# A change to a kernel

A Trainium2 kernel in Tile for eight cores. Each change is traced through the code before it is run; then its result is given, and at the end why.

## The inputs

From the reference program:

~~~python
D_MODEL = 2048
BATCH = 1
SEQ = 256
DEPTH = 1
HEAD_DIM = 128
DIFF_HEADS = D_MODEL // 512
DIFF_V_DIM = 2 * HEAD_DIM
FOX_HEADS = D_MODEL // 256
Q_BLOCK = 128
ROPE_THETA = 10000.0
N_GROUPS = 4
EXPERTS_PER_GROUP = 8
N_EXPERTS = N_GROUPS * EXPERTS_PER_GROUP
TOP_K = 2
EXPERT_FF = D_MODEL // 4
MOE_BLOCK = 128
LN_EPS = 1e-5
DEEPNORM_ALPHA = (2 * DEPTH) ** 0.25
DEEPNORM_BETA = (8 * DEPTH) ** -0.25
DIFF_QK_COLS = DIFF_HEADS * 2 * HEAD_DIM
DIFF_V_COLS = DIFF_HEADS * DIFF_V_DIM
FOX_QK_COLS = FOX_HEADS * HEAD_DIM
FOX_V_COLS = FOX_HEADS * HEAD_DIM
GATE_COLS = 2 * D_MODEL
IN_SIZES = (DIFF_QK_COLS, DIFF_QK_COLS, DIFF_V_COLS, FOX_QK_COLS, FOX_QK_COLS, FOX_V_COLS, FOX_HEADS, GATE_COLS)
IN_COLS = sum(IN_SIZES)
IN_SPLITS = tuple(np.cumsum(IN_SIZES)[:-1].tolist())
VALUE_SEGMENTS = (2, 5)
kernel_name = "hybrid_diffattn_fox_hmoe_deepnorm"
~~~

The reference program's inputs, by name, type and shape, before any split over the cores:

~~~text
x: bfloat16 [1, 256, 2048]
w_in: bfloat16 [1, 2048, 10248]
b_forget: bfloat16 [1, 8]
lam_q1: bfloat16 [1, 128]
lam_k1: bfloat16 [1, 128]
lam_q2: bfloat16 [1, 128]
lam_k2: bfloat16 [1, 128]
diff_norm_g: bfloat16 [1, 4, 256]
w_proj_diff: bfloat16 [1, 1024, 2048]
w_proj_fox: bfloat16 [1, 1024, 2048]
w_out: bfloat16 [1, 2048, 2048]
ln1_g: bfloat16 [1, 2048]
ln1_b: bfloat16 [1, 2048]
w_router_group: bfloat16 [1, 2048, 4]
b_router_group: bfloat16 [1, 4]
w_router_expert: bfloat16 [1, 4, 2048, 8]
b_router_expert: bfloat16 [1, 4, 8]
w_gate: bfloat16 [1, 32, 2048, 512]
w_up: bfloat16 [1, 32, 2048, 512]
w_down: bfloat16 [1, 32, 512, 2048]
ln2_g: bfloat16 [1, 2048]
ln2_b: bfloat16 [1, 2048]
~~~

## The kernel

This version passes the check below.

~~~python
import math
import numpy as np
import ml_dtypes
from concourse import mybir, bass
BF = mybir.dt.bfloat16
F32 = mybir.dt.float32
FP = mybir.dt.float16
U32 = mybir.dt.uint32
I32 = mybir.dt.int32
AX = ("core_a", "core_b", "hbm")
AF = mybir.ActivationFunctionType
OP = mybir.AluOpType
XL = mybir.AxisListType
ALL = [list(range(8))]
ALPHA = 2.0 ** 0.25
LAM_INIT = 0.8 - 0.6 * math.exp(0.0)
EPS = 1e-5
SCALE = 128 ** -0.5
CAP = 64
LIM = 64
def input_shard_spec():
    return {
        "w_gate": (None, AX, None, None),
        "w_up": (None, AX, None, None),
        "w_down": (None, AX, None, None),
        "w_proj_diff": (None, None, AX),
        "w_proj_fox": (None, None, AX),
        "w_out": (None, AX, None),
    }
def _tables():
    bf = ml_dtypes.bfloat16
    inv = 10000.0 ** (-np.arange(0, 128, 2, dtype=np.float32) / 128.0)
    ang = np.arange(256, dtype=np.float32)[:, None] * inv[None, :]
    cos = np.concatenate([np.cos(ang), np.cos(ang)], 1).T
    sin = np.concatenate([np.sin(ang), np.sin(ang)], 1).T
    rope = np.zeros((2, 128, 2, 256), np.float32)
    rope[0, :, 0], rope[0, :, 1] = cos, sin
    rope[1, :, 0], rope[1, :, 1] = 1.0, 0.0
    i = np.arange(128)
    ident = np.eye(128, dtype=np.float32)
    strict = (i[:, None] < i[None, :]).astype(np.float32)
    e16 = np.zeros((128, 16), np.float32)
    e16[i, i % 16] = 1.0
    blk = np.stack([i < 64, i >= 64], 1) * 0.25
    s16 = np.zeros((128, 4, 128), np.float32)
    for k in range(4):
        for r in range(128):
            s16[k * 4 + (r // 16) % 4, k, r] = 1.0
    iota = np.broadcast_to(np.arange(1, 65, dtype=np.float32)[None], (128, 64))
    iota8 = np.broadcast_to(np.arange(8, dtype=np.float32)[None], (128, 8))
    ch = np.concatenate([ident, strict, e16, blk, iota, iota8], 1).astype(np.float16)
    s16 = s16[0:16].reshape(16, 512).astype(bf)
    return rope.astype(np.float16), ch, s16
def kernel(tc, ins, outs):
    nc = tc.nc
    V, S, G, PE, SP = nc.vector, nc.scalar, nc.gpsimd, nc.tensor, nc.sync
    rope_np, ch_np, s16_np = _tables()
    rope_d = nc.inline_tensor(rope_np, name="rope_tab")
    ch_d = nc.inline_tensor(ch_np, name="ch_tab")
    s16_d = nc.inline_tensor(s16_np, name="s16_tab")
    md_np = np.zeros((2, 128, 4), np.float32)
    md_np[0, :, 0] = 1.0
    md_np[1, :, 1] = 1.0
    md_d = nc.inline_tensor(md_np, name="md_tab")
    from contextlib import ExitStack
    es2 = ExitStack()
    with ExitStack() as es:
        es.enter_context(tc.manual_schedule(engines={
            mybir.EngineType.PE, mybir.EngineType.DVE, mybir.EngineType.Activation, mybir.EngineType.SP, mybir.EngineType.Pool}))
        cst = es.enter_context(tc.sbuf_pool(name="cst", bufs=1))
        wp = es.enter_context(tc.sbuf_pool(name="wp", bufs=1))
        big = es.enter_context(tc.sbuf_pool(name="big", bufs=1))
        ps = es.enter_context(tc.psum_pool(name="ps", bufs=8))
        NW = 16
        S_preload = nc.scalar.preload_act_table_set
        DEPTH = 4
        issued = []
        smalls = []
        def spdma(out, in_, throttle=True):
            d = SP.dma_start(out=out, in_=in_)
            if throttle:
                if len(issued) >= DEPTH:
                    tc.add_manual_dep(d.ins, issued[-DEPTH].ins.name,
                                      mybir.DependencyInfo(mybir.DependencyClass.Sync, mybir.DependencyReason.DATA),
                                      reason="bounded prefetch queue")
                issued.append(d)
                if smalls:
                    o, i_ = smalls.pop(0)
                    SP.dma_start(out=o, in_=i_)
            return d
        def W(shape, name, dt=BF):
            return wp.tile(shape, dt, name=name, tag="w", bufs=NW)
        def C(shape, dt, name):
            return cst.tile(shape, dt, name=name)
        def T(shape, dt, name):
            return cst.tile(shape, dt, name=name, tag="t2k", bufs=8)
        def P(shape, dt=F32, name="pb"):
            t = ps.tile([128, 512], F32, name=name, tag="b", bufs=8)
            ap = t[:] if dt == F32 else t[:].bitcast(dt)
            return ap
        x = ins["x"][0]
        w_in = ins["w_in"][0].rearrange("(j p) c -> p j c", p=128)
        nc.scalar.preload_act_table_set("natural_log_exp_and_others")
        ch = C([128, 346], FP, "ch")
        S.dma_start(out=ch[:], in_=ch_d[:])
        identh, strict = ch[:, 0:128], ch[:, 128:256]
        e16, blk = ch[:, 256:272], ch[:, 272:274]
        identb = C([128, 128], BF, "identb")
        V.tensor_copy(identb[:], identh)
        ident = identb[:]
        x_sb = W([128, 2, 2048], "x_sb")
        for hh in range(2):
            for b in range(2):
                spdma(x_sb[:, b, hh * 1024:(hh + 1) * 1024], x[b * 128:(b + 1) * 128, hh * 1024:(hh + 1) * 1024])
        pid = SP.partition_id()
        pida = S.partition_id()
        wf = C([128, 16, 2], BF, "wf")
        S.dma_start(out=wf[:], in_=w_in[:, :, bass.ds((pida % 4) * 2 + 6144, 2)])
        rope = big.tile([128, 2, 256], FP, name="rope", tag="C", bufs=1)
        S.dma_start(out=rope[:], in_=rope_d[bass.ds(pida // 4, 1)].rearrange("o p a t -> p (o a) t"))
        s16t = C([16, 512], BF, "s16t")
        S.dma_start(out=s16t[:], in_=s16_d[:])
        s16 = s16t[:].rearrange("p (k r) -> p k r", k=4)
        def Cap(shape, dt, name):
            return C(shape, dt, name)[:]
        rotm, selz = Cap([128, 128], FP, "rotm"), Cap([128, 240], FP, "selz")
        blkf = Cap([128, 2], F32, "blkf")
        mask, ones_b, ones_h = Cap([128, 128], BF, "mask"), Cap([128, 128], BF, "ones_b"), Cap([128, 128], FP, "ones_h")
        tri2, same4, nsame4 = Cap([128, 256], F32, "tri2"), Cap([128, 128], F32, "same4"), Cap([128, 128], F32, "nsame4")
        ident_f, epsc = Cap([128, 128], F32, "ident_f"), Cap([128, 4], F32, "epsc")
        iota_f = Cap([128, 72], F32, "iota_f")
        ones_f, iota1, iota8 = tri2[:, 128:256], iota_f[:, 0:64], iota_f[:, 64:72]
        def derive_tables():
            V.tensor_scalar(rotm[:, 0:64], identh[:, 64:128], -1.0, None, OP.mult)
            V.tensor_copy(rotm[:, 64:128], identh[:, 0:64])
            V.memset(ones_b, 1.0)
            V.memset(ones_h, 1.0)
            V.memset(tri2[:, 128:256], 1.0)
            V.memset(epsc, 0.0)
            V.memset(epsc[:, 1:2], EPS)
            V.tensor_scalar(mask, strict, -1e30, None, OP.mult)
            V.tensor_tensor(tri2[:, 0:128], strict, identh, OP.add)
            V.tensor_copy(blkf, blk)
            for k in range(2):
                V.tensor_scalar(same4[:, k * 64:(k + 1) * 64].rearrange("p (a c) -> p a c", a=4),
                                e16.unsqueeze(1).to_broadcast([128, 4, 16]), blkf[:, k:k + 1], None, OP.mult)
            V.tensor_scalar(nsame4, same4, -1.0, None, OP.mult)
            V.memset(selz, 0.0)
            V.tensor_copy(selz[:, 112:128], e16)
            V.tensor_copy(ident_f, identh)
            V.tensor_copy(iota_f, ch[:, 274:346])
        base = pid * 256 + (pid // 4) * 2048
        wsec = {}
        def wload(nm, off, bb):
            t = W([128, 16, 256], "w" + nm)
            for hh in range(4):
                spdma(t[:, hh * 4:(hh + 1) * 4, :], w_in[:, hh * 4:(hh + 1) * 4, bass.ds(bb + off, 256)])
            wsec[nm] = t
        md = C([128, 4], F32, "md")
        bfg = C([128, 2], BF, "bfg")
        lamv = T([1, 4, 128], BF, "lamv")
        dng = C([128, 2], BF, "dng")
        xown = C([128, 512], BF, "xown")
        lnp = C([16, 512], BF, "lnp")
        wrb = big.tile([64, 32 * 76], BF, name="wrb", tag="B", bufs=1)
        wrr = wrb[:, 0:128].rearrange("p (j g) -> p j g", g=4)
        wre = wrb[:, 128:1152].rearrange("p (g j e) -> p g j e", g=4, j=32)
        br = C([1, 40], BF, "br")
        V.memset(br[:, 4:8], -3e38)
        sm_ = smalls.append
        sm_((md[:], md_d[bass.ds(pid // 4, 1)].rearrange("o p a -> p (o a)")))
        sm_((bfg[:], ins["b_forget"][:, bass.ds((pid % 4) * 2, 2)].to_broadcast([128, 2])))
        for k, nm in enumerate(("lam_q1", "lam_k1", "lam_q2", "lam_k2")):
            sm_((lamv[:, k, :], ins[nm][:, :]))
        sm_((dng[:], ins["diff_norm_g"][0][bass.ds(pid % 4, 1)].rearrange("o (e p) -> p (o e)", p=128)))
        sm_((wrr, ins["w_router_group"][0].rearrange("(p j) g -> p j g", j=32)))
        for g in range(4):
            sm_((wre[:, g], ins["w_router_expert"][0, g].rearrange("(p j) e -> p j e", j=32)))
        for k, nm in enumerate(("ln1_g", "ln1_b", "ln2_g", "ln2_b")):
            sm_((lnp[k * 4:(k + 1) * 4, :], ins[nm].rearrange("o (q f) -> (o q) f", q=4)))
        for b in range(2):
            sm_((xown[b * 64:(b + 1) * 64, :], x[bass.ds(pid * 16 + b * 128, 16), :].rearrange("p (q f) -> q p f", q=4)))
        sm_((br[:, 0:4], ins["b_router_group"][:, :]))
        sm_((br[:, 8:40], ins["b_router_expert"][:, :, :].rearrange("o g e -> o (g e)")))
        gbase = pid * 256
        wload("k", 1024, base)
        wload("q", 0, base)
        wload("v", 2048, base)
        wload("g0", 6152, gbase)
        wload("g1", 8200, gbase)
        wg2 = [wsec["g0"], wsec["g1"]]
        wpj = W([128, 2, 8, 256], "wpj")
        for k, nm in enumerate(("w_proj_diff", "w_proj_fox")):
            for hh in range(2):
                spdma(wpj[:, k, hh * 4:hh * 4 + 4], ins[nm][0].rearrange("(j p) c -> p j c", p=128)[:, hh * 4:hh * 4 + 4, :])
        wout = W([128, 2, 2048], "wout")
        for hh in range(2):
            for k in range(2):
                spdma(wout[:, k, hh * 1024:(hh + 1) * 1024],
                      ins["w_out"][0, k * 128:(k + 1) * 128, hh * 1024:(hh + 1) * 1024])
        xT = W([128, 16, 256], "xT")
        for jj in range(4):
            tp = P(None, BF, "tp").rearrange("p (j t) -> p j t", j=4)
            for j4 in range(4):
                for b in range(2):
                    j = jj * 4 + j4
                    PE.transpose(tp[:, j4, b * 128:(b + 1) * 128], x_sb[:, b, j * 128:(j + 1) * 128], ident)
            (V.tensor_copy if jj % 2 == 0 else S.copy)(xT[:, jj * 4:(jj + 1) * 4, :], tp)
        derive_tables()
        qk = {}
        pqs = {}
        def proj_qk(nm):
            pq = P(None, F32, "pq").rearrange("p (h t) -> p h t", h=2)
            for h in range(2):
                for j in range(16):
                    PE.matmul(pq[:, h, :], wsec[nm][:, j, h * 128:(h + 1) * 128], xT[:, j, :],
                              start=j == 0, stop=j == 15)
            raw = T([128, 2, 256], FP, "raw" + nm)
            S.copy(raw[:], pq)
            t1 = T([128, 2, 256], F32, "t1" + nm)
            V.tensor_tensor(t1[:], pq, rope[:, 0:1, :].to_broadcast([128, 2, 256]), OP.mult)
            pqs[nm] = (raw, t1)
        def rope_qk(nm):
            raw, t1 = pqs[nm]
            pr = P(None, F32, "pr").rearrange("p (h t) -> p h t", h=2)
            PE.matmul(pr, rotm, raw[:], start=True, stop=True)
            t2 = T([128, 2, 256], F32, "t2" + nm)
            V.tensor_tensor(t2[:], pr, rope[:, 1:2, :].to_broadcast([128, 2, 256]), OP.mult)
            r = C([128, 2, 256], FP, "r" + nm)
            V.tensor_tensor(r[:], t1[:], t2[:], OP.add)
            qk[nm] = r
        proj_qk("k")
        pf = P(None, F32, "pf")
        for b in range(2):
            for j in range(16):
                PE.matmul(pf[:, b * 2:b * 2 + 2], xT[:, j, b * 128:(b + 1) * 128], wf[:, j, :],
                          start=j == 0, stop=j == 15)
        rope_qk("k")
        z = C([128, 4], F32, "zf")
        V.tensor_tensor(z[:].rearrange("p (b h) -> p b h", b=2), pf[:, 0:4].rearrange("p (b h) -> p b h", b=2),
                        bfg[:].unsqueeze(1).to_broadcast([128, 2, 2]), OP.add)
        za = C([128, 4], F32, "za")
        S.activation(za[:], z[:], AF.Abs)
        S.activation(za[:], za[:], AF.Exp, scale=-1.0)
        S.activation(za[:], za[:], AF.Ln, bias=1.0)
        nl = C([128, 4], F32, "nl")
        V.scalar_tensor_tensor(nl[:], z[:], 0.0, za[:], OP.min, OP.subtract)
        V.tensor_scalar(nl[:], nl[:], -1.0 / SCALE, md[:, 1:2], OP.mult, OP.mult)
        nlb = T([128, 4, 128], F32, "nlb")
        V.tensor_copy(nlb[:], nl[:].unsqueeze(2).to_broadcast([128, 4, 128]))
        proj_qk("q")
        lp = T([1, 2, 128], F32, "lp")
        ls = C([1, 8], F32, "ls")
        V.tensor_tensor(lp[:, 0, :], lamv[:, 0, :], lamv[:, 1, :], OP.mult)
        V.tensor_tensor(lp[:, 1, :], lamv[:, 2, :], lamv[:, 3, :], OP.mult)
        V.tensor_reduce(ls[:, 0:2], lp[:], XL.X, OP.add)
        S.activation(ls[:, 2:4], ls[:, 0:2], AF.Exp)
        V.tensor_tensor(ls[:, 4:5], ls[:, 3:4], ls[:, 2:3], OP.subtract)
        V.tensor_scalar(ls[:, 4:5], ls[:, 4:5], -LAM_INIT, None, OP.add)
        pv = P(None, F32, "pv").rearrange("p (b e) -> p b e", b=2)
        v_sb = C([128, 2, 256], FP, "v_sb")
        for b in range(2):
            for j in range(16):
                PE.matmul(pv[:, b, :], xT[:, j, b * 128:(b + 1) * 128], wsec["v"][:, j, :],
                          start=j == 0, stop=j == 15)
            if b == 0:
                rope_qk("q")
        plm = P(None, F32, "plm")
        PE.matmul(plm[:, 0:1], ones_f[0:1, :], ls[:, 4:5], start=True, stop=True)
        sc = C([128, 8], F32, "sc")
        V.tensor_copy(sc[:, 0:1], plm[:, 0:1])
        V.tensor_tensor(sc[:, 1:2], sc[:, 0:1], md[:, 0:1], OP.mult)
        V.tensor_tensor(sc[:, 2:3], sc[:, 1:2], md[:, 1:2], OP.add)
        gm = C([128, 2], F32, "gm")
        V.tensor_scalar(gm[:], dng[:], 1.0 - LAM_INIT, md[:, 0:1], OP.mult, OP.mult)
        V.tensor_scalar(gm[:], gm[:], md[:, 1:2], None, OP.add)
        mdh = C([128, 1], F32, "mdh")
        V.tensor_scalar(mdh[:], md[:, 0:1], -0.5, None, OP.mult)
        S.copy(v_sb[:], pv)
        pgs = {}
        def gate(k, c):
            if c == 0:
                pgs[k] = P(None, F32, "pg").rearrange("p (c t) -> p c t", c=2)
            for j in range(16):
                PE.matmul(pgs[k][:, c, :], wg2[k][:, j, c * 128:(c + 1) * 128], xT[:, j, :], start=j == 0, stop=j == 15)
        AT = [C([128, 2, 256], FP, f"AT{m}") for m in range(2)]
        sps = {}
        for i in range(2):
            n = 128 * (i + 1)
            for h in range(2):
                sp_ = P(None, F32, "sp")
                PE.matmul(sp_[:, 0:n], qk["q"][:, h, i * 128:(i + 1) * 128], qk["k"][:, h, 0:n], start=True, stop=False)
                PE.matmul(sp_[:, 0:n], nlb[:, h, :], tri2[:, 0:n], start=False, stop=False)
                if i == 1:
                    PE.matmul(sp_[:, 128:256], nlb[:, 2 + h, :], tri2[:, 0:128], start=False, stop=False)
                PE.matmul(sp_[:, n - 128:n], ident, mask, start=False, stop=True)
                sps[i, h] = sp_
        gate(0, 0)
        aa, prob, rs = {}, {}, {}
        mxs = {}
        for i in range(2):
            n = 128 * (i + 1)
            for h in range(2):
                sp_ = sps[i, h]
                mx = C([128, 2], F32, f"mx{i}{h}")
                mxs[i, h] = mx
                V.tensor_reduce(mx[:, 0:1], sp_[:, 0:n], XL.X, OP.max)
                V.tensor_scalar(mx[:, 0:1], mx[:, 0:1], -SCALE, None, OP.mult)
                pr_ = big.tile([128, n], F32, name=f"prob{i}{h}", tag="Y", bufs=4)
                S.activation(pr_[:], sp_[:, 0:n], AF.Exp, bias=mx[:, 0:1], scale=SCALE, accum_out=mx[:, 1:2])
                prob[i, h] = pr_
        for i in range(2):
            n = 128 * (i + 1)
            for h in range(2):
                ri = C([128, 1], F32, f"ri{i}{h}")
                V.reciprocal(ri[:], mxs[i, h][:, 1:2])
                rs[i, h] = ri
            cc_ = C([128, 3], F32, f"cc{i}")
            V.tensor_tensor(cc_[:, 0:1], rs[i, 1][:], sc[:, 1:2], OP.mult)
            V.tensor_tensor(cc_[:, 1:2], rs[i, 1][:], sc[:, 2:3], OP.mult)
            V.tensor_tensor(cc_[:, 2:3], rs[i, 0][:], md[:, 0:1], OP.mult)
            for m in range(2):
                tmp = T([128, n], F32, f"tmp{i}{m}")
                S.mul(tmp[:], prob[i, 1][:], cc_[:, m:m + 1])
                a = T([128, n], FP, f"a{i}{m}")
                V.scalar_tensor_tensor(a[:], prob[i, 0][:], rs[i, 0][:] if m == 0 else cc_[:, 2:3], tmp[:], OP.mult, OP.add)
                aa[i, m] = a
        gate(0, 1)
        for i in range(2):
            n = 128 * (i + 1)
            for m in range(2):
                tpa = P(None, FP, "tpa")
                for kt in range(i + 1):
                    PE.transpose(tpa[:, kt * 128:(kt + 1) * 128], aa[i, m][:, kt * 128:(kt + 1) * 128], identh)
                (S.copy if m == 0 else V.tensor_copy)(AT[m][:, 0:i + 1, i * 128:(i + 1) * 128],
                                                      tpa[:, 0:n].rearrange("p (k q) -> p k q", q=128))
        po = P(None, F32, "po").rearrange("p (e q) -> p e q", e=2)
        for m in range(2):
            PE.matmul(po[:, m, :], v_sb[:, 0, m * 128:(m + 1) * 128], AT[m][:, 0, :], start=True, stop=False)
            PE.matmul(po[:, m, 128:256], v_sb[:, 1, m * 128:(m + 1) * 128], AT[m][:, 1, 128:256], start=False, stop=True)
        sq = T([128, 2, 256], BF, "sq")
        S.activation(sq[:], po, AF.Square)
        wrc = wrb[:, 1152:2432].rearrange("p (j c) -> p j c", c=40)
        V.memset(wrc[:, :, 4:8], 0.0)
        V.tensor_copy(wrc[:, :, 0:4], wrr)
        V.tensor_copy(wrc[:, :, 8:40].rearrange("p j (g e) -> p j g e", g=4), wre.rearrange("p g j e -> p j g e"))
        pws = []
        for hh in range(2):
            pw = P(None, BF, "pw").rearrange("p (j r) -> p j r", j=16)
            for j in range(16):
                PE.transpose(pw[0:40, j, :], wrc[:, hh * 16 + j, :], ident[0:64, 0:64])
            pws.append(pw)
        pss = P(None, F32, "pss")
        for m in range(2):
            PE.matmul(pss[:, 0:256], ones_b, sq[:, m, :], start=m == 0, stop=m == 1)
        rr = T([128, 256], F32, "rr")
        epst = C([128, 1], F32, "epst")
        V.memset(epst[:], EPS)
        S.activation(rr[:], pss[:, 0:256], AF.Ln, bias=epst[:], scale=1.0 / 256)
        S.activation(rr[:], rr[:], AF.Exp, scale=mdh[:])
        gate(1, 0)
        gate(1, 1)
        oT = C([128, 2, 256], FP, "oT")
        for m in range(2):
            V.scalar_tensor_tensor(oT[:, m, :], po[:, m, :], gm[:, m:m + 1], rr[:], OP.mult, OP.mult)
        oA = big.tile([128, 8, 512], FP, name="oA", tag="A", bufs=1)
        rcv = big.tile([128, 2, 2048], FP, name="rcv", tag="C", bufs=1)
        cc1 = es2.enter_context(tc.collective(replica_groups=ALL, shared_outs=[oA[:], rcv[:]], sems=3))
        inc1 = cc1.remote_dma_broadcast_einops(oA[:], oT[:].rearrange("p e t -> p (e t)"), remote_sem=cc1.sems[0], repeat="R p f -> S p R f")
        cc1.wait_inc(cc1.sems[0], inc1, acquire=[oA[:]])
        wrT = W([40, 64, 32], "wrT")
        S_preload("silu_and_others")
        sg = [T([128, 2, 256], F32, f"sg{k}") for k in range(2)]
        S.activation(sg[0][:], pgs[0], AF.Tanh, scale=0.5)
        S.activation(sg[1][:], pgs[1], AF.Tanh, scale=0.5)
        S_preload("exp_and_others")
        for hh in range(2):
            V.tensor_copy(wrT[:, :, hh * 16:(hh + 1) * 16], pws[hh][0:40].rearrange("p j r -> p r j"))
        pw2 = P(None, BF, "pw2")[:, 0:640].rearrange("p (j c) -> p j c", j=16)
        wrTf = wrT[:].rearrange("c p j -> c (p j)")
        gb = C([128, 4, 512], BF, "gb")
        pgb = [P(None, F32, "pgb") for k in range(2)]
        for k in range(2):
            PE.matmul(pgb[k], s16[:, k, :], lnp[:], start=True, stop=True)
        for j in range(16):
            PE.transpose(pw2[:, j, :], wrTf[:, j * 128:(j + 1) * 128], ident[0:40, 0:40])
        for k in range(2):
            V.tensor_scalar(sg[k][:], sg[k][:], 0.5, 0.5, OP.mult, OP.add)
        S.copy(gb[:, 0, :], pgb[0])
        S.copy(gb[:, 1, :], pgb[1])
        wr = C([128, 16, 40], BF, "wr")
        V.tensor_copy(wr[:], pw2)
        pgb = [P(None, F32, "pgb") for k in range(2)]
        for k in range(2):
            PE.matmul(pgb[k], s16[:, 2 + k, :], lnp[:], start=True, stop=True)
            S.copy(gb[:, 2 + k, :], pgb[k])
        def pe_fill(n):
            pd = P(None, F32, "pd")
            for k in range(n):
                PE.matmul(pd, ident, xT[:, 0:2, :].rearrange("p a b -> p (a b)"), start=True, stop=True)
        mT = T([128, 2, 256], FP, "mT")
        pus = [P(None, F32, "pu").rearrange("p (c t) -> p c t", c=2) for k in range(2)]
        for c in range(2):
            for k in range(2):
                for j in range(8):
                    r, e = k * 4 + j // 2, j % 2
                    PE.matmul(pus[k][:, c, :], wpj[:, k, j, c * 128:(c + 1) * 128], oA[:, r, e * 256:(e + 1) * 256],
                              start=j == 0, stop=j == 7)
                V.tensor_tensor(sg[k][:, c], sg[k][:, c], pus[k][:, c], OP.mult)
            V.tensor_tensor(mT[:, c], sg[0][:, c], sg[1][:, c], OP.add)
        pin = big.tile([128, 2, 2048], FP, name="pin", tag="B", bufs=1)
        incs = []
        for b in range(2):
            pms = [P(None, F32, "pm") for n in range(4)]
            for k in range(2):
                for n in range(4):
                    PE.matmul(pms[n], mT[:, k, b * 128:(b + 1) * 128], wout[:, k, n * 512:(n + 1) * 512],
                              start=k == 0, stop=k == 1)
            for n in range(4):
                (V.tensor_copy if n % 2 == 0 else S.copy)(pin[:, b, n * 512:(n + 1) * 512], pms[n])
            incs.append(cc1.remote_dma_broadcast_einops(rcv[:, b], pin[:, b], remote_sem=cc1.sems[1 + b],
                                                        rearrange="R (S p) f -> S (R p) f"))
        xa = T([128, 512], F32, "xa")
        V.tensor_scalar(xa[:], xown[:], ALPHA, None, OP.mult)
        py1 = P(None, F32, "py1")
        PE.matmul(py1, ident_f, xa[:], start=True, stop=False)
        pe_fill(8)
        for b in range(2):
            cc1.wait_inc(cc1.sems[1 + b], incs[b], acquire=[rcv[:, b]])
        es2.close()
        nhalf = C([128, 1], F32, "nhalf")
        V.memset(nhalf[:], -0.5)
        def reduce_k(py, k, rows, stop):
            PE.matmul(py, selz[:, 112 - 16 * k:240 - 16 * k], rows, start=False, stop=stop)
        def stat_ps():
            pst = P(None, F32, "pst")
            PE.matmul(pst[:, 0:3], same4, epsc[:, 0:3], start=True, stop=False)
            return pst
        def layer_norm(pys, pst, kg, name, emit):
            st = C([128, len(pys), 6], F32, "st" + name)
            for k, (py, c0, c1) in enumerate(pys):
                V.bn_stats(st[:, k], py[:, 0:c1 - c0])
            mv = C([128, 2], F32, "mv" + name)
            V.bn_aggr(mv[:], st[:].rearrange("p k s -> p (k s)"))
            PE.matmul(pst[:, 2:3], nsame4, mv[:, 0:1], start=False, stop=False)
            V.scalar_tensor_tensor(mv[:, 1:2], mv[:, 0:1], mv[:, 0:1], mv[:, 1:2], OP.mult, OP.add)
            PE.matmul(pst[:, 0:2], same4, mv[:], start=False, stop=True)
            m2 = C([128, 4], F32, "m2" + name)
            V.tensor_copy(m2[:, 0:3], pst[:, 0:3])
            V.scalar_tensor_tensor(m2[:, 3:4], m2[:, 0:1], m2[:, 2:3], m2[:, 1:2], OP.mult, OP.add)
            rstd = C([128, 1], F32, "rstd" + name)
            G.tensor_tensor(rstd[:], m2[:, 3:4], nhalf[:], OP.pow)
            t = T([128, 512], F32, "lnt" + name)
            for py, c0, c1 in pys:
                V.scalar_tensor_tensor(t[:, c0:c1], py[:, 0:c1 - c0], m2[:, 0:1], gb[:, kg, c0:c1], OP.subtract, OP.mult)
            for py, c0, c1 in pys:
                emit(c0, c1, t[:, c0:c1], rstd)
            return t, rstd
        pst1 = stat_ps()
        for k in range(8):
            reduce_k(py1, k, rcv[:, k // 4, (k % 4) * 512:(k % 4 + 1) * 512], k == 7)
        hb = C([128, 512], FP, "hb")
        def h_out(c0, c1, t, rstd):
            V.scalar_tensor_tensor(hb[:, c0:c1], t, rstd[:], gb[:, 1, c0:c1], OP.mult, OP.add)
        t1_, rstd1 = layer_norm([(py1, 0, 512)], pst1, 0, "1", h_out)
        hA = big.tile([128, 4096], FP, name="hA", tag="A", bufs=1)
        wc = C([128, 2, 4], F32, "wc")
        cc2 = es2.enter_context(tc.collective(replica_groups=ALL, shared_outs=[hA[:], wc[:]], sems=2))
        inc3 = cc2.remote_dma_broadcast_einops(hA[:], hb[:], remote_sem=cc2.sems[0], repeat="R (k p) f -> S (R p) (k f)", sizes={"k": 8})
        ph = P(None, FP, "ph")
        for f in range(4):
            PE.transpose(ph[:, f * 128:(f + 1) * 128], hb[:, f * 128:(f + 1) * 128], identh)
        hTq = T([128, 4, 4, 32], FP, "hTq")
        phv = ph[:, 0:512].rearrange("p (f b q t) -> p f b q t", f=4, b=2, q=4)
        S.copy(hTq[:, :, :, 16:32], phv[:, :, 1])
        V.tensor_copy(hTq[:, :, :, 0:16], phv[:, :, 0])
        pl = P(None, F32, "pl")
        PE.matmul(pl[0:32, 0:40], ones_b[0:1, 0:32], br[:], start=True, stop=False)
        for f in range(4):
            for q in range(4):
                PE.matmul(pl[0:32, 0:40], hTq[:, f, q, :], wr[:, q * 4 + f, :], start=False, stop=q + f == 6)
        mg = C([32, 8], F32, "mg")
        V.max(mg[:], pl[0:32, 0:8])
        ig = C([32, 8], U32, "ig")
        V.max_index(ig[:], mg[:], pl[0:32, 0:8])
        igf = C([32, 2], F32, "igf")
        V.tensor_copy(igf[:, 0:1], ig[:, 0:1])
        V.tensor_scalar(igf[:, 1:2], mg[:, 0:1], -1.0, None, OP.mult)
        ge = C([32, 5], F32, "ge")
        S.activation(ge[:, 0:4], pl[0:32, 0:4], AF.Exp, bias=igf[:, 1:2], accum_out=ge[:, 4:5])
        oh = C([32, 4], F32, "oh")
        V.tensor_scalar(oh[:], iota8[0:32, 0:4], igf[:, 0:1], None, OP.is_equal)
        sm = T([32, 4, 8], F32, "sm")
        V.tensor_tensor(sm[:], pl[0:32, 8:40].rearrange("p (g e) -> p g e", g=4), oh[:].unsqueeze(2).to_broadcast([32, 4, 8]), OP.mult)
        sel = C([32, 8], F32, "sel")
        V.tensor_reduce(sel[:], sm[:].rearrange("p g e -> p e g"), XL.X, OP.add)
        m8 = C([32, 8], F32, "m8")
        V.max(m8[:], sel[:])
        w12 = C([32, 3], F32, "w12")
        V.tensor_tensor(w12[:, 2:3], m8[:, 1:2], m8[:, 0:1], OP.subtract)
        S.activation(w12[:, 1:2], w12[:, 2:3], AF.Exp)
        S_preload("silu_and_others")
        i8 = C([32, 8], U32, "i8")
        V.max_index(i8[:], m8[:], sel[:])
        i8f = C([32, 2], F32, "i8f")
        V.tensor_copy(i8f[:], i8[:, 0:2])
        V.tensor_scalar(w12[:, 0:1], w12[:, 1:2], 1.0, ge[:, 4:5], OP.add, OP.mult)
        V.reciprocal(w12[:, 0:1], w12[:, 0:1])
        r8 = C([32, 2, 8], F32, "r8")
        V.tensor_scalar(r8[:, 0, :], iota8[0:32, :], i8f[:, 0:1], w12[:, 0:1], OP.is_equal, OP.mult)
        V.tensor_tensor(w12[:, 1:2], w12[:, 1:2], w12[:, 0:1], OP.mult)
        V.tensor_scalar(r8[:, 1, :], iota8[0:32, :], i8f[:, 1:2], w12[:, 1:2], OP.is_equal, OP.mult)
        V.tensor_tensor(r8[:, 0, :], r8[:, 0, :], r8[:, 1, :], OP.add)
        wrt = C([32, 4, 8], F32, "wrt")
        V.tensor_tensor(wrt[:], r8[:, 0:1, :].to_broadcast([32, 4, 8]), oh[:].unsqueeze(2).to_broadcast([32, 4, 8]), OP.mult)
        hf = C([128, 512], F32, "hf")
        V.tensor_scalar(hf[:], t1_[:], rstd1[:], ALPHA, OP.mult, OP.mult)
        V.scalar_tensor_tensor(hf[:], gb[:, 1, :], ALPHA, hf[:], OP.mult, OP.add)
        py2 = [P(None, F32, f"py2{k}") for k in range(2)]
        for k in range(2):
            PE.matmul(py2[k][:, 0:256], ident_f, hf[:, k * 256:(k + 1) * 256], start=True, stop=False)
        pst2 = stat_ps()
        pe_fill(8)
        inc4 = cc2.remote_dma_broadcast_einops(wc[:], wrt[:].rearrange("p g e -> p (g e)"), remote_sem=cc2.sems[1],
                                               rearrange="R (b p) (S e) -> S (R p) b e", sizes={"b": 2})
        cc2.wait_inc(cc2.sems[0], inc3, acquire=[hA[:]])
        cc2.wait_inc(cc2.sems[1], inc4, acquire=[wc[:]])
        es2.close()
        mk = C([128, 2, 4], FP, "mk")
        V.tensor_scalar(mk[:], wc[:], 0.0, None, OP.is_gt)
        pp = P(None, F32, "pp")
        PE.matmul(pp[:, 0:8], strict, mk[:].rearrange("p b e -> p (b e)"), start=True, stop=False)
        PE.matmul(pp[:, 4:8], ones_h, mk[:, 0, :], start=False, stop=False)
        PE.matmul(pp[:, 8:12], ones_h, mk[:, 0, :], start=False, stop=False)
        PE.matmul(pp[:, 8:12], ones_h, mk[:, 1, :], start=False, stop=True)
        pos = C([128, 2, 4], F32, "pos")
        V.scalar_tensor_tensor(pos[:].rearrange("p b e -> p (b e)"), pp[:, 0:8], 1.0,
                               mk[:].rearrange("p b e -> p (b e)"), OP.add, OP.mult)
        sel0 = C([128, 2, 4, CAP], FP, "sel0")
        s0f = sel0[:].rearrange("p b e s -> p (b e) s")
        V.tensor_tensor(s0f, iota1.unsqueeze(1).to_broadcast([128, 8, CAP]),
                        pos[:].rearrange("p b e -> p (b e)").unsqueeze(2).to_broadcast([128, 8, CAP]), OP.is_equal)
        cnt = C([1, 1], F32, "cnt")
        V.tensor_reduce(cnt[:], pp[0:1, 8:12], XL.X, OP.max)
        cnt_i = C([1, 1], I32, "cnt_i")
        V.tensor_copy(cnt_i[:], cnt[:])
        wov = C([128, 2, 4], F32, "wov")
        V.scalar_tensor_tensor(wov[:], pos[:], float(LIM), wc[:], OP.is_gt, OP.mult)
        hv = hA[:].rearrange("p (b d) -> p b d", b=2)
        xg = big.tile([128, 16, 4 * CAP], FP, name="xg", tag="C", bufs=1)
        for j2 in range(8):
            px = P(None, F32, "px").rearrange("p (j s) -> p j s", j=2)
            for jj in range(2):
                j = j2 * 2 + jj
                for b in range(2):
                    PE.matmul(px[:, jj, :], hv[:, b, j * 128:(j + 1) * 128], sel0[:, b].rearrange("p e s -> p (e s)"),
                              start=b == 0, stop=b == 1)
            (V.tensor_copy if j2 % 2 == 0 else S.copy)(xg[:, j2 * 2:j2 * 2 + 2, :], px)
        selw = C([128, 2, 4, CAP], FP, "selw")
        V.tensor_tensor(selw[:].rearrange("p b e s -> p (b e) s"), s0f,
                        wc[:].rearrange("p b e -> p (b e)").unsqueeze(2).to_broadcast([128, 8, CAP]), OP.mult)
        ysb = [big.tile([128, 2, 512], FP, name=f"ysb{n}", tag="Y", bufs=4) for n in range(4)]
        sT = C([128, 2, 2, 128], FP, "sT")
        we, wd = {}, {}
        def load_gu(e):
            for nm in ("w_gate", "w_up"):
                src = ins[nm][0, e].rearrange("(j p) f -> p j f", p=128)
                for hh in range(2):
                    t = W([128, 8, 512], f"{nm}{e}{hh}")
                    for h2 in range(4):
                        spdma(t[:, h2 * 2:h2 * 2 + 2, :], src[:, hh * 8 + h2 * 2:hh * 8 + h2 * 2 + 2, :])
                    we[e, nm, hh] = t
        def load_d(e, hh):
            srcd = ins["w_down"][0, e].rearrange("(f p) d -> p f d", p=128)
            t = W([128, 2, 4, 512], f"wd{e}{hh}")
            for n in range(2):
                for h2 in range(2):
                    c0 = (hh * 2 + n) * 512
                    spdma(t[:, n, h2 * 2:h2 * 2 + 2, :], srcd[:, h2 * 2:h2 * 2 + 2, c0:c0 + 512])
            wd[e, hh] = t
        hTs = {}
        def gate_up(e):
            pgu = P(None, F32, "pgu").rearrange("p (g f s) -> p g f s", g=2, f=4)
            for gi, nm in enumerate(("w_gate", "w_up")):
                for j in range(16):
                    for f in range(4):
                        PE.matmul(pgu[:, gi, f, :], we[e, nm, j // 8][:, j % 8, f * 128:(f + 1) * 128],
                                  xg[:, j, e * CAP:(e + 1) * CAP],
                                  start=gi + j + f == 0, stop=(gi, j, f) == (1, 15, 3))
            sl = big.tile([128, 4, CAP], F32, name="sl", tag="sl", bufs=2)
            S.activation(sl[:], pgu[:, 0], AF.Silu)
            hT = big.tile([128, 4, CAP], BF, name="hT", tag="hT", bufs=2)
            V.tensor_tensor(hT[:], sl[:], pgu[:, 1], OP.mult)
            hTs[e] = hT
        def down_pair(e0, c0, c1, py):
            w = c1 - c0
            for f in range(4):
                for e in (e0, e0 + 1):
                    o0 = (e % 2) * 64
                    PE.matmul(py[o0:o0 + 64, 0:w], hTs[e][:, f, :], wd[e, c0 // 1024][:, (c0 // 512) % 2, f, c0 % 512:c0 % 512 + w],
                              start=f == 0, stop=f == 3)
        load_gu(0)
        load_gu(1)
        for hh in range(2):
            load_d(0, hh)
            load_d(1, hh)
        load_gu(2)
        load_gu(3)
        chunks = [(0, 512), (512, 1024), (1024, 1536), (1536, 1792), (1792, 2048)]
        for e in (2, 3):
            for hh in range(2):
                wd[e, hh] = W([128, 2, 4, 512], f"wd{e}{hh}")
        for c0, c1 in chunks:
            for e in (2, 3):
                srcd = ins["w_down"][0, e].rearrange("(f p) d -> p f d", p=128)
                st = wd[e, c0 // 1024][:, (c0 // 512) % 2]
                fs = 2 if c1 - c0 == 512 or (e, c1) == (3, 2048) else 4
                for f0 in range(0, 4, fs):
                    spdma(st[:, f0:f0 + fs, c0 % 512:c0 % 512 + c1 - c0], srcd[:, f0:f0 + fs, c0:c1])
        gate_up(0)
        pT = P(None, FP, "pT")
        for pr2 in range(2):
            for b in range(2):
                k = pr2 * 2 + b
                PE.transpose(pT[:, k * 128:(k + 1) * 128], selw[:, b, pr2 * 2:pr2 * 2 + 2, :].rearrange("p e s -> p (e s)"), identh)
        gate_up(1)
        V.tensor_copy(sT[:].rearrange("p a b t -> p (a b t)"), pT[:, 0:512])
        for n in range(4):
            py = P(None, F32, "pyd")
            down_pair(0, n * 512, n * 512 + 512, py)
            (V.tensor_copy if n % 2 == 0 else S.copy)(ysb[n][:, 0, :], py)
        gate_up(2)
        pin2_ = big.tile([128, 4, 2, 512], FP, name="pin2", tag="B", bufs=1)
        G.memset(pin2_[:], 0.0)
        pin2 = [pin2_[:, n] for n in range(4)]
        n_max = nc.values_load(cnt_i[0:1, 0:1], engines=[mybir.EngineType.PE, mybir.EngineType.DVE, mybir.EngineType.Activation, mybir.EngineType.SP],
                               min_val=0, max_val=256)
        with tc.If(n_max > LIM):
            hTa = W([128, 16, 256], "hTa", FP)
            wt = [W([128, 8, 512], f"ov{k}") for k in range(6)]
            pb = [P(None, F32, f"ovp{k}") for k in range(4)]
            pyo = P(None, F32, "pyo")
            ha = T([128, 4, 256], FP, "ha")
            sa = T([128, 2, 256], F32, "sa")
            for j4 in range(4):
                pt = pb[j4].bitcast(FP).rearrange("p (j t) -> p j t", j=4)
                for j in range(4):
                    for b in range(2):
                        PE.transpose(pt[:, j, b * 128:(b + 1) * 128], hv[:, b, (j4 * 4 + j) * 128:(j4 * 4 + j + 1) * 128], identh)
                V.tensor_copy(hTa[:, j4 * 4:(j4 + 1) * 4, :], pt)
            pv2 = [t.rearrange("p (f t) -> p f t", f=2) for t in pb]
            for e in range(4):
                for gi, nm in enumerate(("w_gate", "w_up")):
                    src = ins[nm][0, e].rearrange("(j p) f -> p j f", p=128)
                    for hh in range(2):
                        S.dma_start(out=wt[gi * 2 + hh][:], in_=src[:, hh * 8:(hh + 1) * 8, :])
                srcd = ins["w_down"][0, e].rearrange("(f p) d -> p f d", p=128)
                wdv = [wt[4 + hh][:].rearrange("p a b -> p (a b)").rearrange("p (f d) -> p f d", f=4) for hh in range(2)]
                for hh in range(2):
                    S.dma_start(out=wdv[hh], in_=srcd[:, :, hh * 1024:(hh + 1) * 1024])
                for gi in range(2):
                    for f in range(4):
                        for j in range(16):
                            PE.matmul(pv2[gi * 2 + f // 2][:, f % 2, :], wt[gi * 2 + j // 8][:, j % 8, f * 128:(f + 1) * 128],
                                      hTa[:, j, :], start=j == 0 and f % 2 == 0, stop=j == 15 and f % 2 == 1)
                for k in range(2):
                    S.activation(sa[:], pv2[k], AF.Silu)
                    V.tensor_tensor(ha[:, 2 * k:2 * k + 2, :], sa[:], pv2[2 + k], OP.mult)
                for b in range(2):
                    for n in range(4):
                        for f in range(4):
                            PE.matmul(pyo, ha[:, f, b * 128:(b + 1) * 128], wdv[n // 2][:, f, (n % 2) * 512:(n % 2 + 1) * 512],
                                      start=f == 0, stop=f == 3)
                        V.scalar_tensor_tensor(pin2[n][:, b, :], pyo, wov[:, b, e:e + 1], pin2[n][:, b, :], OP.mult, OP.add)
        gate_up(3)
        rcv2_ = W([128, 4, 2, 512], "rcv2", FP)
        rcv2 = [rcv2_[:, n] for n in range(4)]
        fin = big.tile([128, 2, 8, 256], BF, name="fin", tag="C", bufs=1)
        cc3 = es2.enter_context(tc.collective(replica_groups=ALL, shared_outs=[rcv2_[:], fin[:]], sems=len(chunks) + 4))
        incs, pms = [], {}
        def comb(c, k):
            c0, c1 = chunks[c]
            n, o, w = c0 // 512, c0 % 512, c1 - c0
            if k == 0:
                pms[c] = [P(None, F32, "pc") for b in range(2)]
                for b in range(2):
                    PE.matmul(pms[c][b][:, 0:w], identh, pin2[n][:, b, o:o + w], start=True, stop=False)
            for b in range(2):
                PE.matmul(pms[c][b][:, 0:w], sT[:, k, b, :], ysb[n][:, k, o:o + w], start=False, stop=k == 1)
        def arrive(c):
            c0, c1 = chunks[c]
            n, o, w = c0 // 512, c0 % 512, c1 - c0
            cc3.wait_inc(cc3.sems[c], incs[c], acquire=[rcv2[n][:, :, o:o + w]])
            for h in range(2):
                lo, hi = max(o, h * 256), min(o + w, (h + 1) * 256)
                for b in range(2):
                    if lo < hi:
                        reduce_k(py2[h][:, lo - h * 256:hi - h * 256], b * 4 + n, rcv2[n][:, b, lo:hi], (n, b) == (3, 1))
        comb(0, 0)
        for c, (c0, c1) in enumerate(chunks):
            n, o, w = c0 // 512, c0 % 512, c1 - c0
            py = P(None, F32, "pyd")
            down_pair(2, c0, c1, py)
            V.tensor_copy(ysb[n][:, 1, o:o + w // 2], py[:, 0:w // 2])
            S.copy(ysb[n][:, 1, o + w // 2:o + w], py[:, w // 2:w])
            if c + 1 < len(chunks):
                comb(c + 1, 0)
            comb(c, 1)
            for b in range(2):
                (V.tensor_copy if b == 0 else S.copy)(pin2[n][:, b, o:o + w], pms[c][b][:, 0:w])
            incs.append(cc3.remote_dma_broadcast_einops(rcv2[n][:, :, o:o + w], pin2[n][:, :, o:o + w],
                                                        remote_sem=cc3.sems[c], rearrange="R (S p) b f -> S (R p) b f"))
            if c > 0:
                arrive(c - 1)
        arrive(len(chunks) - 1)
        ob = T([128, 2, 256], BF, "ob")
        fsem = cc3.sems[len(chunks):]
        finc = []
        def o_out(c0, c1, t, rstd):
            h = c0 // 256
            V.scalar_tensor_tensor(ob[:, h], t, rstd[:], gb[:, 3, c0:c1], OP.mult, OP.add)
            for b in range(2):
                finc.append(cc3.remote_dma_broadcast_einops(
                    fin[:, h, b * 4:(b + 1) * 4].rearrange("p k f -> p (k f)"), ob[b * 64:(b + 1) * 64, h],
                    remote_sem=fsem[h * 2 + b], repeat="R (k p) f -> S (R p) (k f)", sizes={"k": 4}))
        layer_norm([(py2[0], 0, 256), (py2[1], 256, 512)], pst2, 2, "2", o_out)
        for h in range(2):
            for b in range(2):
                cc3.wait_inc(fsem[h * 2 + b], finc[h * 2 + b], acquire=[fin[:, h, b * 4:(b + 1) * 4]])
                (SP if b == 0 else S).dma_start(
                    out=outs[0][0, b * 128:(b + 1) * 128, :].rearrange("t (q h f) -> t q h f", q=4, h=2)[:, :, h, :],
                    in_=fin[:, h, b * 4:(b + 1) * 4, :])
        es2.close()
~~~

## The check

Each version is built for the chip and then run in the instruction-level simulator with its race detector on. The run must end, and the outputs must be finite and agree with the reference within bounds. A version can fail by a data race, a semaphore race, a deadlock, NaN or inf, wrong values, a read of memory that it has not written, or a refusal by the build. The simulator fills memory that was never written with NaN and refuses most reads of bytes that still belong to an earlier tile. Tile gives a tile its slot at its first write; tiles of one tag take their slots in the order in which the code first writes them, while other ready work may be reordered; a deadlock over slots is found when the kernel is built.

## Change 1, to the kernel above

~~~diff
--- before.py
+++ after.py
@@ -84,7 +84,7 @@
                                       mybir.DependencyInfo(mybir.DependencyClass.Sync, mybir.DependencyReason.DATA),
                                       reason="bounded prefetch queue")
                 issued.append(d)
-                if smalls:
+                if smalls and len(issued) % 2 == 0:
                     o, i_ = smalls.pop(0)
                     SP.dma_start(out=o, in_=i_)
             return d
@@ -710,8 +710,9 @@
                 (V.tensor_copy if b == 0 else S.copy)(pin2[n][:, b, o:o + w], pms[c][b][:, 0:w])
             incs.append(cc3.remote_dma_broadcast_einops(rcv2[n][:, :, o:o + w], pin2[n][:, :, o:o + w],
                                                         remote_sem=cc3.sems[c], rearrange="R (S p) b f -> S (R p) b f"))
-            if c > 0:
-                arrive(c - 1)
+            if c > 1:
+                arrive(c - 2)
+        arrive(len(chunks) - 2)
         arrive(len(chunks) - 1)
         ob = T([128, 2, 256], BF, "ob")
         fsem = cc3.sems[len(chunks):]
~~~

### Trace

1. Hunks in order.
   - Hunk 1, in `spdma`: `if smalls:` becomes `if smalls and len(issued) % 2 == 0:`. A queued small load now goes out after every second throttled load. Touched: `md`, `bfg`, `lamv`, `dng`, `wrb`, `lnp`, `xown`, `br`.
   - Hunk 2, in the chunk loop: `arrive(c - 1)` under `c > 0` becomes `arrive(c - 2)` under `c > 1`, with `arrive(len(chunks) - 2)` added after the loop. Touched: `cc3.sems[0..4]`, `rcv2`, the `py2` banks.

2. Entries in `smalls`, in order of `sm_`: 0 `md`; 1 `bfg`; 2-5 `lamv`; 6 `dng`; 7 `wrr`; 8-11 `wre`; 12-15 `lnp` for k = 0..3; 16-17 `xown`; 18 `br[:, 0:4]`; 19 `br[:, 8:40]`. That is 20 loads.

3. Throttled loads. The `x_sb` loop makes 4 calls while `smalls` is empty, so `issued` has length 4. Next come `wload` for k, q, v, g0 and g1 at 4 each, which is 20, then `wpj` with 4 and `wout` with 4: 28 calls, taking `len(issued)` from 5 to 32.
   - Before the change, 28 calls served 20 entries with 8 to spare; the last went out at length 24, the end of `g1`.
   - After it, only even lengths pop. Length 5 pops nothing, 6 pops `md`, 8 pops `bfg`, 18 pops `wrr`, 32 pops the fourteenth.
   - The even lengths 6, 8, ..., 32 number 14. Entries 0-13 go out; 14-19 stay queued.

4. Where do the six leftovers go? The next `spdma` call in the code is in `load_gu(0)`, after `selw`. There lengths 34, 36, ..., 44 pop `lnp` k=2, `lnp` k=3, both `xown` halves and both `br` parts. Are their readers earlier in the code?
   - `PE.matmul(pgb[k], s16[:, k, :], lnp[:], start=True, stop=True)` stands before the output projection. It reads all 16 rows of `lnp`.
   - `V.tensor_scalar(xa[:], xown[:], ALPHA, None, OP.mult)` stands before `py1` is seeded.
   - `PE.matmul(pl[0:32, 0:40], ones_b[0:1, 0:32], br[:], start=True, stop=False)` is in the router.
   All three come before `load_gu(0)`.

5. Could the scheduler lift the late loads above these readers? Dependencies follow the accesses in the order in which the code issues them. A write traced after a read of the same bytes becomes a write that waits for that read. The late loads are therefore held behind the readers, and the data cannot arrive first on any schedule.

6. What do the readers find?
   - `lnp` is `C([16, 512], BF, "lnp")`, a tile of its own with one buffer. Only rows 0-7 have been written when `pgb` is formed. Rows 8-15 have no earlier writer.
   - Does the zero weight in `s16` mask them? For k = 0 it selects rows 0-3 and holds 0 for rows 8-15, but the matmul still contracts over all 16 partitions, and 0 times the NaN fill is NaN. Every row of `gb` would be spoiled.
   - `xown` has no writer at all before `xa`; its first access in the code is a read.
   - `br` has only `V.memset(br[:, 4:8], -3e38)` before its matmul. Columns 0-3 and 8-39 are unwritten.

7. Do the fourteen that went out reach their readers? `md`, `bfg`, `lamv` and `dng` are first read after the `xT` transposes, and `wrr` and `wre` at `wrc`, all after length 32 in the code. Tile's tracking orders each reader behind its DMA. Those close.

8. Hunk 2 by hand. Trips c = 0 and 1 arrive nothing; c = 2 runs `arrive(0)`, c = 3 `arrive(1)`, c = 4 `arrive(2)`; after the loop come `arrive(3)` and `arrive(4)`. Each chunk arrives once.
   - Each wait uses its own `cc3.sems[c]` and `incs[c]`. At c = 2 `incs` holds 3 entries, so index 0 exists, and no second increment can fill a wait.
   - `rcv2` slices are disjoint by chunk, so a later broadcast does not overwrite an unread slice.
   - `arrive` creates no PSUM tile. The live tiles stay `py2` (2), `pst2` (1), `pc` (up to 4) and `pyd` (1): 8 slots.
   - The stop condition `(n, b) == (3, 1)` is still met by chunk 3 (1536-1792) for h = 0 and chunk 4 for h = 1. Both are the last additions to their banks, and they precede `layer_norm`. This hunk closes.

9. Forecast: the delayed arrivals are harmless, while halving the rate of small loads leaves six of twenty queued past their readers. The first such reader in the code is the `pgb` matmul on `lnp` rows 8-15; `xown` and `br` follow. This is certain on every schedule. The expected failure is a read of memory that was never written; a NaN report from the same bytes is the second candidate, and a build refusal over the unwritten `xown` the third.

Verdict before the run: it reads memory that it has not written, or goes out of bounds (chance of passing: 2 in 100).

### Result

The version read memory that it had not written, or went out of bounds.

~~~text
concourse.bass_interp.WorkerFailure: Worker process crashed during simulation: 1 (exit code 1), 2 (exit code 1), 3 (exit code 1), 4 (exit code 1), 5 (exit code 1), 6 (exit code 1), 7 (exit code 1), 8 (exit code 1)
Worker 1 raised RuntimeError: Attempt to read data for sbuf tensor lnp_145 (id: 29) accessed memory that's partially uninitialized
(The other workers' errors are in this exception's `raised`, and on stderr.)
~~~

## Trying a fix

Steps 3, 4 and 6 found this fault: the message's `lnp_145`, "partially uninitialized", is `lnp` with only rows 0-7 loaded. The repair must issue all six leftovers, `xown` and `br` included, before their readers; a drain after `wout` keeps the halved rate beside the 28 throttled loads.

~~~diff
--- before.py
+++ after.py
@@ -199,4 +199,7 @@
                 spdma(wout[:, k, hh * 1024:(hh + 1) * 1024],
                       ins["w_out"][0, k * 128:(k + 1) * 128, hh * 1024:(hh + 1) * 1024])
+        while smalls:
+            o, i_ = smalls.pop(0)
+            SP.dma_start(out=o, in_=i_)
         xT = W([128, 16, 256], "xT")
         for jj in range(4):
~~~

Fourteen small loads still go out at even lengths 6 to 32, and the drain issues the other six before any reader in the code, so the readers wait for them. No tile or slot is added, and each destination is written once by a load. The remaining risk is the later `arrive` order, which the first fault hid; each chunk keeps its own semaphore and `rcv2` slice, so it weighs little. Chance of passing: 93 in 100.

The patched version passed the check.

The run confirms that draining the queue before `xT` makes the version pass, with the later `arrive` calls in place; it was not run on a chip. It does not test those calls alone. The patch cures the fault and keeps the halved rate beside the 28 throttled loads. It gives up spacing for the last six small loads, which go out together. Another place to mend is the condition in `spdma`, with a rate that sends all 20.

## Why change 1 failed

The rule comes from the check: a read by `PE.matmul` or a VectorE instruction of bytes that nothing has written yet fails, and a load that the code issues after the read cannot supply them. Before the change, one pop at each length from 5 to 24 emptied the queue with 8 calls to spare, so every small load stood before its reader.

By the code, a chip would be harmed too: the `ln2` parameters, the residual `xown` and the router bias would be whatever SBUF held (not run).

The trace in hindsight. Steps 3, 4 and 6 decided it: the count of pops, the place of the next `spdma` call, and the readers that stand before it.

False, step 3: "18 pops `wrr`". Lengths 6, 8, 10, 12, 14, 16, 18 pop entries 0 to 6, so 18 pops `dng` and `wrr` goes at 20. The slip changes nothing, since 32 still pops entry 13.

The counts that carry the verdict hold: 28 calls, last original pop at length 24, six pops at 34 to 44.

The result settles the ranking in step 9: an uninitialized read, with no build refusal over `xown`. Step 8's closing of the later `arrive` calls fits the patched version, which passes with them in place.

To carry over. When a change slows a queue that is drained as a side effect of other calls, count the drains that occur before each queued item's first reader against that item's place in the queue, and look for a flush of the remainder.
